# A change to a kernel

A Trainium2 kernel in Tile. Each change is traced through the code before it is run; then its result is given, and at the end why.

## The inputs

From the reference program:

~~~python
D_MODEL = 1024
BATCH = 1
SEQ = 256
DEPTH = 2
CHUNK = 64
D_POOL = D_MODEL // 4
POOL_WINDOWS = (2, 4, 8, 16)
N_POOL_GROUPS = len(POOL_WINDOWS)
POOL_GROUP = D_POOL // N_POOL_GROUPS
D_GMLP = 3 * D_MODEL // 8
GMLP_HEADS = 4
GMLP_HEAD_DIM = D_GMLP // GMLP_HEADS
GMLP_BLOCK = 128
D_CONV = D_MODEL - D_POOL - D_GMLP
CONV_WIDTH = 31
D_MIX = D_POOL + D_GMLP + D_CONV
D_IN = D_POOL + 2 * D_GMLP + 2 * D_CONV
D_FF = 2816
N_EXPERTS = 8
TOP_K = 2
D_FF_EXPERT = 3584
N_DENSE = (DEPTH + 1) // 2
N_MOE = DEPTH // 2
EPS = 1e-6
kernel_name = "hybrid_pool_gmlp_conv_moe_trunk"
_drawn_inputs = setup_inputs
def setup_inputs(seed: int = 0) -> dict:
    key = jax.random.key(seed)
    k = jax.random.split(key, 26)
    f32 = jnp.float32
    nrm = lambda kk, shape, s: jax.random.normal(kk, shape, f32) * s
    return {
        "x": nrm(k[0], (BATCH, SEQ, D_MODEL), 1.0),
        "norm1_g": 1.0 + nrm(k[1], (DEPTH, D_MODEL), 0.05),
        "w_in": nrm(k[2], (DEPTH, D_MODEL, D_IN), D_MODEL ** -0.5),
        "pool_w": nrm(k[3], (DEPTH, N_POOL_GROUPS, POOL_GROUP, POOL_GROUP), POOL_GROUP ** -0.5),
        "pool_scale": 1.0 + nrm(k[4], (DEPTH, D_POOL), 0.1),
        "gm_norm_g": 1.0 + nrm(k[5], (DEPTH, D_GMLP), 0.05),
        "gm_ws": nrm(k[6], (DEPTH, GMLP_HEADS, GMLP_BLOCK, GMLP_BLOCK), 0.5 * GMLP_BLOCK ** -0.5),
        "gm_b": 1.0 + nrm(k[7], (DEPTH, GMLP_HEADS, GMLP_BLOCK), 0.1),
        "conv_dw_w": nrm(k[8], (DEPTH, CONV_WIDTH, D_CONV), CONV_WIDTH ** -0.5),
        "conv_dw_b": nrm(k[9], (DEPTH, D_CONV), 0.02),
        "conv_ln_g": 1.0 + nrm(k[10], (DEPTH, D_CONV), 0.05),
        "conv_ln_b": nrm(k[11], (DEPTH, D_CONV), 0.02),
        "conv_pw_w": nrm(k[12], (DEPTH, D_CONV, D_CONV), D_CONV ** -0.5),
        "conv_pw_b": nrm(k[13], (DEPTH, D_CONV), 0.02),
        "w_out": nrm(k[14], (DEPTH, D_MIX, D_MODEL), D_MIX ** -0.5),
        "norm2_g": 1.0 + nrm(k[15], (DEPTH, D_MODEL), 0.05),
        "ffn_wg": nrm(k[16], (N_DENSE, D_MODEL, D_FF), D_MODEL ** -0.5),
        "ffn_wu": nrm(k[17], (N_DENSE, D_MODEL, D_FF), D_MODEL ** -0.5),
        "ffn_wd": nrm(k[18], (N_DENSE, D_FF, D_MODEL), D_FF ** -0.5),
        "moe_router": nrm(k[19], (N_MOE, D_MODEL, N_EXPERTS), D_MODEL ** -0.5),
        "moe_wg": nrm(k[20], (N_MOE, N_EXPERTS, D_MODEL, D_FF_EXPERT), D_MODEL ** -0.5),
        "moe_wu": nrm(k[21], (N_MOE, N_EXPERTS, D_MODEL, D_FF_EXPERT), D_MODEL ** -0.5),
        "moe_wd": nrm(k[22], (N_MOE, N_EXPERTS, D_FF_EXPERT, D_MODEL), D_FF_EXPERT ** -0.5),
        "final_g": 1.0 + nrm(k[23], (D_MODEL,), 0.05),
    }
def setup_inputs(seed=0):
    import zlib
    import numpy as np
    out = dict(_drawn_inputs(seed))
    spreads = {}
    factors = {}
    for name, (base, spread) in spreads.items():
        noise = np.random.default_rng([zlib.crc32(name.encode()), seed]).standard_normal(out[name].shape)
        drawn = base * np.exp(spread * noise) if base else spread * noise
        out[name] = __import__('jax').numpy.asarray(drawn.astype(out[name].dtype))
    for name, factor in factors.items():
        out[name] = (out[name] * factor).astype(out[name].dtype)
    return out
~~~

## The kernel

This version passes the check below. Parts that the changes do not touch are left out, as marked.

~~~python
from contextlib import ExitStack
import numpy as np
import concourse.bass as bass
import concourse.tile as tile
from concourse import mybir
from concourse._compat import with_exitstack
F32 = mybir.dt.float32
F32R = mybir.dt.float32r
I32 = mybir.dt.int32
AF = mybir.ActivationFunctionType
ALU = mybir.AluOpType
AX = mybir.AxisListType
P = 128
D = 1024
S = 256
NT = 2
DEPTH = 2
KD = D // P
DC = 384
NCT = DC // P
HEADS = 4
HD = DC // HEADS
CW = 31
DPOOL = 256
DFF = 2816
NFC = DFF // 256
E = 8
DFE = 3584
NEC = DFE // 512
EPS = 1e-6
QW = 1024
WINDOWS = (2, 4, 8, 16)
HALO = 16
GROUPS = (("c0", 256), ("c1", 256), ("c2", 256), ("a", DPOOL), ("v", DC), ("u", DC))
LOOKAHEAD = 4
RAW = 2048
NRAW = 14
POOLED = 'vvvppppppvppvvvvppvvpp'
ZQ = 3
NSIDE = 12
FILL = [(11, 0), (4, 0), (1, 0), (21, 0), (0, 0), (0, 0), (18, 7), (0, 13), (0, 3), (11, 13), (1, 0), (0, 0), (0, 0), (0, 0), (3, 0), (6, 0), (99, 99)]
PC_DW = 0
PC_DWB = PC_DW + NCT * CW
PC_LNG = PC_DWB + NCT
PC_LNB = PC_LNG + NCT
PC_PWB = PC_LNB + NCT
PC_PS = PC_PWB + NCT
PC_GMB = PC_PS + 2
PC_N = PC_GMB + HEADS
CC_ID = 0
CC_TRI = CC_ID + P
CC_IOTA = CC_TRI + P
CC_LT = CC_IOTA + P
CC_N = CC_LT + E * E
CM_F = 0
CM_H = CM_F + 4 * P
CM_P = CM_H + 4 * HALO
CM_N = CM_P + 4 * HALO
class Stream:
# ... lines 60 to 77 left out
    def loads(self, upto):
        while self.loaded < min(upto, len(self.pieces)):
            self.tiles[self.loaded] = self.load(self.pieces[self.loaded])
            self.loaded += 1
    def pump(self, ahead=LOOKAHEAD, pool=False):
        while self.cut < min(self.freed + ahead, len(self.units)):
            i, off, n, last, whole = self.units[self.cut]
            src = self.tiles[i][:, off:off + n]
            self.parts[self.cut] = src if whole else self.split(src, n, pool)
            self.cut += 1
            if last and not whole:
                self.loads(i + 1 + NRAW)
    def get(self):
        self.used += 1
        return self.parts.pop(self.used - 1)
    def done(self, pool=False):
        i, _, _, last, whole = self.units[self.freed]
        self.freed += 1
        if last and whole:
            self.loads(i + 1 + NRAW)
        self.pump(pool=pool)
@with_exitstack
def trunk_kernel(ctx, tc, x_in, w_in, w_out, ffn_gu, ffn_d, moe_g, moe_u, moe_d, router,
                 params, gains, gm_gain, gm_wsT, pool_w, conv_pw, consts, pool_m, out):
    nc = tc.nc
    PS = bass.MemoryType.PSUM
    con = ctx.enter_context(tc.tile_pool(name="con", bufs=1))
    raw = ctx.enter_context(tc.tile_pool(name="raw", bufs=NRAW))
    spl = ctx.enter_context(tc.tile_pool(name="spl", bufs=LOOKAHEAD))
    acc = ctx.enter_context(tc.tile_pool(name="acc", bufs=4, space=PS))
    gup = ctx.enter_context(tc.tile_pool(name="gup", bufs=2, space=PS))
    tpp = ctx.enter_context(tc.tile_pool(name="tpp", bufs=2, space=PS))
    wk = ctx.enter_context(tc.tile_pool(name="wk", bufs=2))
    hp = ctx.enter_context(tc.tile_pool(name="hp", bufs=1))
    ctx.enter_context(tc.manual_schedule())
    V, A, G, T = nc.vector, nc.scalar, nc.gpsimd, nc.tensor
    def load(src):
        w = raw.tile([P, RAW], F32, tag="raw", name="wraw")
        nc.sync.dma_start(out=w[:, :src.shape[1]], in_=src)
        return w
    def split(src, n, pool):
        hi = spl.tile([P, QW], F32R, tag="whi", name="whi")
        lo = spl.tile([P, QW], F32R, tag="wlo", name="wlo")
        A.activation(hi[:, :n], src, AF.Copy)
        (G if pool else V).tensor_tensor(out=lo[:, :n], in0=src, in1=hi[:, :n], op=ALU.subtract)
        return hi, lo
# ... lines 124 to 126 left out
        for _, width in GROUPS:
# ... lines 128 to 139 left out
    def expert_chunks(opening):
        ch = []
        last = E * NEC
        for i in range(last + 1):
            per = 1 if i >= last - 1 else 2
            if i < last:
                ch += [(w[i // NEC, i % NEC], [QW] * 4, bool(i) or w is moe_u or not opening, per) for w in (moe_g, moe_u)]
            if i:
                ch.append((moe_d[(i - 1) // NEC, (i - 1) % NEC], [QW] * 3 + [512] * 2 if i == last else [QW] * 4,
                           True, per))
        return ch
    W = Stream(load, split, chunks + expert_chunks(True))
    cst = con.tile([P, CC_N], F32, name="cst")
    A.dma_start(out=cst[:], in_=consts)
# ... lines 154 to 156 left out
    x = con.tile([P, NT, D], F32, name="x")
    def load_x(t):
        for hf in range(2):
            nc.sync.dma_start(out=x[:, t, hf * 512:(hf + 1) * 512],
                              in_=x_in[t * P:(t + 1) * P, hf * 512:(hf + 1) * 512])
    par = con.tile([P, DEPTH, PC_N], F32, name="par")
    mh = con.tile([P, 1], F32, name="mh")
    V.memset(mh[:], -0.5)
    one = con.tile([P, 1], F32, name="one")
    V.memset(one[:], 1.0)
    ones = one[:].broadcast_to([P, P])
    rt = con.tile([P, KD, E], F32, name="rt")
    sel = con.tile([P, NT, E], F32, name="sel")
    gate = con.tile([P, NT, E], F32, name="gate")
    pos = con.tile([P, NT, E], F32, name="pos")
    def split_x(ps, hi, lo):
        A.activation(hi, ps, AF.Copy)
        V.tensor_tensor(out=lo, in0=ps, in1=hi, op=ALU.subtract)
    def mm3(ps, xh, xl, wh, wl, start, stop):
        T.matmul(ps, xh, wh, start=start, stop=False)
        T.matmul(ps, xh, wl, start=False, stop=False)
        T.matmul(ps, xl, wh, start=False, stop=stop)
    def mm_halves(ps, xh, xl, w, k0, n):
        for kk in range(n):
            k = k0 + kk
            for hf in range(2):
                sl = slice(kk * 512 + hf * 256, kk * 512 + (hf + 1) * 256)
                o = ps[:, hf * 256:(hf + 1) * 256]
                T.matmul(o, xh[:, k, :], w[0][:, sl], start=(k == 0 and hf == 0), stop=False, skip_group_check=True)
                T.matmul(o, xh[:, k, :], w[1][:, sl], start=False, stop=False, skip_group_check=True)
                T.matmul(o, xl[:, k, :], w[0][:, sl], start=False, stop=(k == KD - 1), skip_group_check=True)
    def mm_unit(ps, xh, xl, w, k0, n, width, last=KD, started=False):
        for kk in range(n):
            sl = slice(kk * width, (kk + 1) * width)
            k = k0 + kk
            mm3(ps, xh[:, k, :], xl[:, k, :], w[0][:, sl], w[1][:, sl],
                k == 0 and not started, k == last - 1)
    def rsqrt(dst, src, scalar1, op0):
        V.tensor_scalar(out=dst, in0=src, scalar1=scalar1, scalar2=EPS, op0=op0, op1=ALU.add)
        G.tensor_tensor(out=dst, in0=dst, in1=mh[:], op=ALU.pow)
    def gain(i):
        g = wk.tile([P, D], F32, tag="gain", name="gain", bufs=2)
        nc.sync.dma_start(out=g[:], in_=gains[i:i + 1, :].broadcast_to([P, D]))
        return g
    def transposes(src, n):
        ps = tpp.tile([P, 4, P], F32, tag="tp", name="tps")
        for j in range(n):
            T.transpose(ps[:, j, :], src[:, j * P:(j + 1) * P], ident)
        return ps
    def rms_start(t, hold=None):
        hs = hold[0][t] if hold else [wk.tile([P, 512], F32, tag="h", name="h", bufs=3) for _ in range(2)]
        return hs, wk.tile([P, 2], F32, tag="ss", name="ss"), hold and hold[1]
    def rms_half(t, hf, state, add=None):
        hs, ss, g = state
        sl = slice(hf * 512, (hf + 1) * 512)
        xs = x[:, t, sl]
        if add is not None:
            V.tensor_tensor(out=xs, in0=add[:], in1=xs, op=ALU.add)
        if g:
            V.tensor_tensor(out=hs[hf][:], in0=xs, in1=g[:, sl], op=ALU.mult)
        A.activation(add[:] if g else hs[hf][:], xs, AF.Square, scale=1.0 / 32.0, accum_out=ss[:, hf:hf + 1])
    def rms_root(state):
        ss = state[1]
        rsqrt(ss[:, 0:1], ss[:, 0:1], ss[:, 1:2], ALU.add)
    def rms_end(t, g, state):
        hs, ss, left = state
        if left:
            return hs, ss
        for hf in range(2):
            sl = slice(hf * 512, (hf + 1) * 512)
            V.scalar_tensor_tensor(out=hs[hf][:], in0=x[:, t, sl], scalar=ss[:, 0:1], in1=g[:, sl],
                                   op0=ALU.mult, op1=ALU.mult)
        return hs
    def rms(t, g, add=None, hold=None):
        state = rms_start(t, hold)
        for hf in range(2):
            rms_half(t, hf, state, add and add[hf])
        rms_root(state)
        return rms_end(t, g, state)
    def across(name, t, shape=(KD, P), dtype=F32R):
        return hp.tile([P, *shape], dtype, tag="%s%d" % (name, t), name=name)
    def flipper():
        hh, hl = [None] * NT, [None] * NT
        def put(t, hs):
            hh[t], hl[t] = across("hh", t), across("hl", t)
            for q in range(2):
                ps = transposes(hs[q], 4)
                split_x(ps[:], hh[t][:, 4 * q:4 * q + 4, :], hl[t][:, 4 * q:4 * q + 4, :])
        return hh, hl, put
    def small_loads(l, mx, stage):
        if stage == 0:
            if l == 0:
                nc.sync.dma_start(out=par[:], in_=params)
            mx.gm_g = mx.pool.tile([P, DC], F32, name="gm_g")
            nc.sync.dma_start(out=mx.gm_g[:], in_=gm_gain[l:l + 1, :].broadcast_to([P, DC]))
            mx.wsT = mx.pool.tile([P, HEADS, P], F32, name="wsT")
            nc.sync.dma_start(out=mx.wsT[:], in_=gm_wsT[l])
        else:
            mx.cm = mx.pool.tile([P, CM_N], F32, name="cm")
            nc.sync.dma_start(out=mx.cm[:], in_=pool_m)
            mx.pbd = mx.pool.tile([P, 2, P], F32, name="pbd")
# ... lines 258 to 263 left out
    def mixing(l, mx, hh, hl, second):
        pool = mx.pool
        tmp = lambda name: wk.tile([P, 512], F32, tag="h", name=name, bufs=3)
        small = lambda name: pool.tile([P, S], F32, tag="th", name=name, bufs=3)
        cb = pool.tile([P, NCT, CW - 1 + S], F32, name="cb")
        mix_f = pool.tile([P, NT, 4, P], F32, name="mixf")
        banks = [gup.tile([P, 2, S], F32, tag="gu", name="ps_conv") for _ in range(2)]
        sums = [banks[c % 2][:, c // 2, :] for c in range(NCT)]
        part = pool.tile([P, S], F32, name="part")
        waiting, side = [], []
        plan = iter(FILL)
        def fill():
            n, m = next(plan)
            for f in side[:m]:
                f()
            del side[:m]
            while n and any(q for _, q in waiting):
                c, q = max(((c, q) for c, q in waiting if q), key=lambda w: (w[0] % 2 != fill.last, len(w[1])))
                fill.last = c % 2
                q.pop(0)()
                n -= 1
        fill.last = None
        turn = [0]
        def done():
            W.done(pool=POOLED[min(turn[0], len(POOLED) - 1)] == "p")
            turn[0] += 1
        def tap(c, k, n):
# ... lines 291 to 293 left out
            if k < n:
                if k == 0:
                    A.activation(part[:], i, AF.Identity, scale=wcol, bias=bias)
                else:
                    pt = pool.tile([P, S], F32, tag="pt", name="pt", bufs=3)
# ... lines 299 to 307 left out
        def conv(c, n=0):
            rest = [lambda k=k: tap(c, k, n) for k in range(n, CW)]
            side.extend(lambda k=k: tap(c, k, n) for k in range(n))
            if n:
                side.append(lambda: waiting.append((c, rest)))
            else:
                waiting.append((c, rest))
        def glu_a(ps):
            pv = ps[:].rearrange("p (t n) -> p t n", t=NT)
            th = small("th")
            tv = th[:].rearrange("p (t n) -> p t n", t=NT)
            A.activation(tv, pv[:, :, P:], AF.Tanh, scale=0.5)
            V.scalar_tensor_tensor(out=tv, in0=tv, scalar=1.0, in1=pv[:, :, :P], op0=ALU.add, op1=ALU.mult)
            return th
        def glu_b(c, th):
            ps = transposes(th, NT)
            A.activation(cb[:, c, CW - 1:], ps[:, :NT, :].rearrange("p t n -> p (t n)"), AF.Copy, scale=0.5)
        def narrow(ps, t):
            return ps[:, t * 256:(t + 1) * 256]
        G.memset(cb[:, :, :CW - 1], 0.0)
        pc = [acc.tile([P, 512], F32, tag="acc", name="ps_c") for _ in range(2)]
        us = [W.get() for _ in range(4)]
# ... lines 330 to 340 left out
        mx.pw = wk.tile([P, NCT, DC], F32, tag="gain", name="pw", bufs=2)
        nc.sync.dma_start(out=mx.pw[:], in_=conv_pw[l])
        ps = acc.tile([P, 512], F32, tag="acc", name="ps_c")
        us = [W.get() for _ in range(2)]
# ... lines 345 to 356 left out
        pa = acc.tile([P, 512], F32, tag="acc", name="ps_a")
        us = [W.get() for _ in range(2)]
# ... lines 359 to 369 left out
        pv = [acc.tile([P, 512], F32, tag="acc", name="ps_v") for _ in range(NT)]
# ... lines 371 to 385 left out
        for t in range(NT):
            v = tmp("vn")[:, :DC]
            ss = pool.tile([P, 1], F32, tag="ssv", name="ssv", bufs=2)
# ... lines 389 to 392 left out
        pu = [acc.tile([P, 512], F32, tag="acc", name="ps_u") for _ in range(NT)]
        pz = [None] * NT
        for q in range(4):
# ... lines 396 to 406 left out
            if q == ZQ:
                for t in range(NT):
                    pz[t] = acc.tile([P, 512], F32, tag="acc", name="ps_z")
# ... lines 410 to 421 left out
        po = [[acc.tile([P, 512], F32, tag="acc", name="ps_o") for _ in range(2)] for _ in range(NT)]
        def out_unit(q, hf):
            u = W.get()
            for t in range(NT):
                for kk in range(2):
                    T.matmul(po[t][hf][:], mix_f[:, t, 2 * q + kk, :], u[:, kk * 512:(kk + 1) * 512],
                             start=(q == 0 and kk == 0), stop=False)
            done()
# ... lines 430 to 447 left out
        us = [W.get() for _ in range(4)]
        def products(t, i):
            mm_unit(po[t][i // 2][:], mix[t][:, 0], mix[t][:, 1], us[i], 2 * (i % 2), 2, 512, started=True, last=4)
        return products, po
    def conv_a(t, cb):
        ps = tpp.tile([P, 4, P], F32, tag="tp", name="ps_ct")
        for c in range(NCT):
            T.transpose(ps[:, c, :], cb[:, c, CW - 1 + t * P:CW - 1 + (t + 1) * P], ident)
        return ps
    def conv_b(ps, mx, tmp):
        st = mx.pool.tile([P, 6], F32, tag="st", name="st", bufs=2)
        mv = mx.pool.tile([P, 2], F32, tag="mv", name="mv", bufs=2)
        pf = ps[:, :NCT, :].rearrange("p c s -> p (c s)")
        V.bn_stats(st[:], pf)
        V.bn_aggr(mv[:], st[:])
        V.tensor_scalar(out=mv[:, 1:2], in0=mv[:, 1:2], scalar1=EPS, scalar2=None, op0=ALU.add)
        G.tensor_tensor(out=mv[:, 1:2], in0=mv[:, 1:2], in1=mh[:], op=ALU.pow)
        xn = tmp("xn")[:, :DC]
        V.tensor_scalar(out=xn, in0=pf, scalar1=mv[:, 0:1], scalar2=mv[:, 1:2],
                        op0=ALU.subtract, op1=ALU.mult)
        return xn
    def conv_c(l, xn, tmp):
        ps = transposes(xn, NCT)
        sT = tmp("sT")[:, :DC]
        for c in range(NCT):
            A.activation(sT[:, c * P:(c + 1) * P], ps[:, c, :], AF.Silu,
                         scale=par[:, l, PC_LNG + c:PC_LNG + c + 1], bias=par[:, l, PC_LNB + c:PC_LNB + c + 1])
        return sT
    def conv_d(l, t, sT, pw, mix):
        ps = tpp.tile([P, 4, P], F32, tag="tp", name="pps")
        for d in range(NCT):
            for c in range(NCT):
                T.matmul(ps[:, d, :], pw[:, c, d * P:(d + 1) * P], sT[:, c * P:(c + 1) * P],
                         start=(c == 0), stop=(c == NCT - 1))
        for d in range(NCT):
            b = par[:, l, PC_PWB + d:PC_PWB + d + 1]
            A.activation(mix[:, 0, 1 + d, :], ps[:, d, :], AF.Identity, bias=b)
            V.scalar_tensor_tensor(out=mix[:, 1, 1 + d, :], in0=ps[:, d, :], scalar=b,
                                   in1=mix[:, 0, 1 + d, :], op0=ALU.add, op1=ALU.subtract)
    def pool_a(t, aS, cm, small):
        ps = tpp.tile([P, 512], F32, tag="tp", name="ps_m")
# ... lines 489 to 502 left out
    def pool_b(l, t, dT, pbd, mix_f):
        ps = tpp.tile([P, 512], F32, tag="tp", name="ps_b")
        for c in range(2):
            T.matmul(ps[:, c * P:(c + 1) * P], pbd[:, c, :], dT[:, c * P:(c + 1) * P], start=True, stop=True)
        for c in range(2):
            sc = par[:, l, PC_PS + c:PC_PS + c + 1]
            A.activation(mix_f[:, t, c, :], ps[:, c * P:(c + 1) * P], AF.Copy, scale=sc)
    def ffn(ff, hh, hl, second, g_next):
        y = []
        def swish(gu):
            s = ff.tile([P, 256], F32, tag="silu", name="silu", bufs=4)
            A.activation(s[:], gu[:, :256], AF.Silu)
            V.tensor_tensor(out=s[:], in0=s[:], in1=gu[:, 256:], op=ALU.mult)
            return s
        def flip_act(s):
            ah = ff.tile([P, 2, P], F32R, tag="ah", name="ah", bufs=4)
            al = ff.tile([P, 2, P], F32R, tag="al", name="al", bufs=4)
            ps = transposes(s, 2)
            split_x(ps[:, :2, :], ah[:], al[:])
            return ah, al
        def down(c, t, j, a, u):
            for hf in range(2):
                sl = slice(hf * 512, (hf + 1) * 512)
                mm3(y[t][hf][:], a[0][:, j, :], a[1][:, j, :], u[0][:, sl], u[1][:, sl],
                    c == 0 and j == 0, c == NFC - 1 and j == 1)
        act = None
        for c in range(NFC):
            if c:
                gu = [gup.tile([P, 512], F32, tag="gu", name="ps_gu") for _ in range(NT)]
            else:
                gu = [acc.tile([P, 512], F32, tag="acc", name="ps_gu0") for _ in range(NT)]
            held = c in (0, NFC - 1)
            us = []
            for q in range(4):
                us.append(W.get())
                for t in range(1 if held else NT):
                    if c == 0 and q == 3:
                        second()
                    mm_halves(gu[t], hh[t], hl[t], us[q], 2 * q, 2)
                if not held:
                    W.done()
                if c == 1 and q == 1:
                    act = [flip_act(s[t]) for t in range(NT)]
# ... lines 546 to 553 left out
            if c == 0:
                y += [[acc.tile([P, 512], F32, tag="acc", name="ffn_y") for _ in range(2)] for _ in range(NT)]
# ... lines 556 to 566 left out
        us = [W.get() for _ in range(4)]
        def products(t, i):
            if i == 2 and t == 0:
                last.append(flip_act(s[1]))
            down(NFC - 2 + i // 2, t, i % 2, (act if i < 2 else last)[t], us[i])
        return products, y
    def boundary(products, ps, g, put, early, hold=None):
        for i in range(4):
            products(0, i)
        hs0 = rms(0, g, ps[0], hold)
        state = None
        for i in range(4):
            if i == 3:
                put(0, hs0)
            products(1, i)
            if i < 2:
                W.done(pool=i == 1)
            if early and i == 2:
                state = rms_start(1, hold)
                rms_half(1, 0, state, ps[1][0])
        if not early:
            state = rms_start(1, hold)
            rms_half(1, 0, state, ps[1][0])
        rms_half(1, 1, state, ps[1][1])
        rms_root(state)
        W.done()
        hs1 = rms_end(1, g, state)
        W.done()
        return hs0, hs1
    lt = cst[:, CC_LT:CC_LT + E * E].rearrange("p (a b) -> p a b", a=E)
    def logits(t, hh, hl, rts):
        ps = acc.tile([P, 512], F32, tag="acc", name="ps_r")
        for k in range(KD):
            T.matmul(ps[:, :2 * E], hh[t][:, k, :], rts[:, k, :], start=(k == 0), stop=False)
            T.matmul(ps[:, :2 * E], hl[t][:, k, :], rts[:, k, :], start=False, stop=(k == KD - 1))
        return ps
    def choose(t, ps, ss, mo):
        L = mo.tile([P, E], F32, tag="L", name="L", bufs=2)
        A.activation(L[:], ps[:, E:2 * E], AF.Copy)
        V.tensor_tensor(out=L[:], in0=ps[:, :E], in1=L[:], op=ALU.add)
        V.tensor_scalar(out=L[:], in0=L[:], scalar1=ss, scalar2=None, op0=ALU.mult)
        La = L[:].unsqueeze(2).broadcast_to([P, E, E])
        Lb = L[:].unsqueeze(1).broadcast_to([P, E, E])
        gt = mo.tile([P, E, E], F32, tag="gt", name="gt")
        eq = mo.tile([P, E, E], F32, tag="eq", name="eq")
        V.tensor_tensor(out=eq[:], in0=Lb, in1=La, op=ALU.is_equal)
        V.tensor_tensor(out=gt[:], in0=Lb, in1=La, op=ALU.is_gt)
        V.tensor_tensor(out=eq[:], in0=eq[:], in1=lt, op=ALU.mult)
        V.tensor_tensor(out=gt[:], in0=gt[:], in1=eq[:], op=ALU.add)
        rank = mo.tile([P, E], F32, tag="rank", name="rank", bufs=2)
        V.tensor_reduce(out=rank[:], in_=gt[:], axis=AX.X, op=ALU.add)
        V.tensor_scalar(out=sel[:, t, :], in0=rank[:], scalar1=2.0, scalar2=None, op0=ALU.is_lt)
        return L
    def places(t):
        ps = acc.tile([P, 512], F32, tag="acc", name="ps_p")
        T.matmul(ps[:, :E], tri, sel[:, t, :], start=True, stop=(t == 0))
        if t:
            T.matmul(ps[:, :E], ones, sel[:, 0, :], start=False, stop=True)
        V.scalar_tensor_tensor(out=pos[:, t, :], in0=ps[:, :E], scalar=1.0, in1=sel[:, t, :],
                               op0=ALU.add, op1=ALU.mult)
    def weigh_a(t, L, mo):
        sv = mo.tile([P, E], F32, tag="sv", name="sv", bufs=2)
        vs = mo.tile([P, 1], F32, tag="vs", name="vs", bufs=2)
        V.tensor_tensor(out=sv[:], in0=sel[:, t, :], in1=L[:], op=ALU.mult)
        V.tensor_reduce(out=vs[:], in_=sv[:], axis=AX.X, op=ALU.add)
        V.tensor_scalar(out=vs[:], in0=vs[:], scalar1=-0.5, scalar2=None, op0=ALU.mult)
        return sv, vs
    def weigh_b(t, L, sv, vs):
        A.activation(sv[:], L[:], AF.Tanh, bias=vs[:])
    def weigh_c(t, sv):
        V.tensor_scalar(out=sv[:], in0=sv[:], scalar1=0.5, scalar2=0.5, op0=ALU.mult, op1=ALU.add)
        V.tensor_tensor(out=gate[:, t, :], in0=sv[:], in1=sel[:, t, :], op=ALU.mult)
    def overflow(mo):
        ps = tpp.tile([P, 512], F32, tag="tp", name="ps_n")
        for t in range(NT):
            T.matmul(ps[:, :E], ones, sel[:, t, :], start=(t == 0), stop=(t == NT - 1))
        most = mo.tile([P, 1], F32, name="most")
        V.tensor_reduce(out=most[:], in_=ps[:, :E], axis=AX.X, op=ALU.max)
        mosti = mo.tile([P, 1], I32, name="mosti")
        V.tensor_copy(mosti[:], most[:])
        return mosti
    def experts(mo, tok, W, gf, rest=None, opening=None):
        xe = {}
        def gather(e):
            Sg = wk.tile([P, NT, P], F32, tag="h", name="Sg", bufs=3)
            for t in range(NT):
                V.tensor_scalar(out=Sg[:, t, :], in0=iota1, scalar1=pos[:, t, e:e + 1],
                                scalar2=None, op0=ALU.is_equal)
            yield
            xs = across("hh", e % 2, dtype=F32)
            for q in range(2):
                ps = tpp.tile([P, 4, P], F32, tag="tp", name="ps_x")
                for kk in range(4):
                    k = 4 * q + kk
                    for t in range(NT):
                        T.matmul(ps[:, kk, :], tok[:, t, k * P:(k + 1) * P], Sg[:, t, :],
                                 start=(t == 0), stop=(t == NT - 1))
                (A.activation if q else V.tensor_copy)(xs[:, 4 * q:4 * q + 4, :], ps[:], *([AF.Copy] if q else []))
                yield
            ST = mo.tile([P, NT, P], F32R, tag="ST", name="ST", bufs=2)
            ps = tpp.tile([P, NT, P], F32, tag="tp", name="ps_s")
            for t in range(NT):
                T.transpose(ps[:, t, :], Sg[:, t, :], ident)
            A.activation(ST[:], ps[:], AF.Copy)
            xe[e] = (xs, None, ST, Sg)
            yield
        def down_half(c, j, hf, u, ah, y):
            sl = slice(hf * 512, (hf + 1) * 512)
            for r in range(0, P, 32):
                T.matmul(y[hf][r:r + 32, :], ah[:, j, r:r + 32], u[:, sl],
                         start=(c == 0 and j == 0), stop=(c == NEC - 1 and j == 3))
        def rows(ps, xs, w, k0, i):
            for kk in range(2):
                k = k0 + kk
                for n0, n in ((0, 512),) if i == 0 else ((0, 256), (256, 256)):
                    for r in (0, 64):
                        T.matmul(ps[r:r + 64, n0:n0 + n], xs[:, k, r:r + 64], w[:, kk * 512 + n0:kk * 512 + n0 + n],
                                 start=(k == 0 and n0 == 0), stop=(k == KD - 1), skip_group_check=True)
        def cut_y(y, hf):
            yh = wk.tile([P, 512], F32R, tag="h", name="yh", bufs=3)
            if hf:
                yl = mo.tile([P, 512], F32R, tag="yl", name="yl")
            else:
                yl = wk.tile([P, 512], F32R, tag="h", name="yl", bufs=3)
            split_x(y[hf][:], yh[:], yl[:])
            return yh, yl
        def combine(e, hf, yh, yl, after=None):
            ST = xe[e][2]
            for t in range(NT):
                ps = tpp.tile([P, 512], F32, tag="tp", name="ps_y")
                T.matmul(ps[:], ST[:, t, :], yh[:], start=True, stop=False)
                T.matmul(ps[:], ST[:, t, :], yl[:], start=False, stop=True)
                xs = x[:, t, hf * 512:(hf + 1) * 512]
                V.scalar_tensor_tensor(out=xs, in0=ps[:], scalar=gate[:, t, e:e + 1], in1=xs,
                                       op0=ALU.mult, op1=ALU.add)
                if after:
                    after(t, hf)
        pend = None
        late, flip = [], []
        opened = opening(gather(0)) if opening else list(gather(0))
        for e in range(E):
            coming = gather(e + 1) if e + 1 < E else iter(())
            for c in range(NEC):
                xs = xe[e][0]
                ps = []
                s = mo.tile([P, 512], F32, tag="silu2", name="silu2", bufs=1)
                for i in range(2):
                    ps.append(gup.tile([P, 512], F32, tag="gu", name="ps_gu"))
                    if opening and e + c + i == 0:
                        for t in range(NT):
                            T.matmul(ps[0][:], xe[0][3][:, t, :], opened[t][:], start=(t == 0), stop=(t == NT - 1))
                        A.activation(s[:], ps[0][:], AF.Copy)
                        continue
                    for q in range(4):
                        rows(ps[i], xs, W.get(), 2 * q, i)
                        W.done()
                        if i == 0 and q == 1 and flip:
                            flip.pop()()
                        if i == 0 and q in (1, 3) and late:
                            combine(*late.pop(0))
                    if i == 0:
                        A.activation(s[:], ps[0][:], AF.Silu)
                V.tensor_tensor(out=s[:], in0=s[:], in1=ps[1][:], op=ALU.mult)
                steps = [None] * 4
                if pend:
                    def step(j, pend=pend):
                        _, pc, ah, y = pend
                        u = W.get()
                        for hf in range(2):
                            down_half(pc, j, hf, u, ah, y)
                        W.done()
                    steps = [lambda j=j: step(j) for j in range(4)]
                if pend:
                    for f in steps:
                        f()
                    if pend[1] == NEC - 1:
                        late = [(pend[0], hf) + cut_y(pend[3], hf) for hf in range(2)]
                if c > 1:
                    next(coming, None)
                if c == 0:
                    y = [acc.tile([P, 512], F32, tag="acc", name="ps_ye") for _ in range(2)]
                ah = mo.tile([P, 4, P], F32, tag="eah", name="eah")
                def turn(s=s, ah=ah):
                    tp = transposes(s, 4)
                    A.activation(ah[:, :2, :], tp[:, :2, :], AF.Copy)
                    V.tensor_copy(ah[:, 2:, :], tp[:, 2:, :])
# ... lines 753 to 756 left out
                if rest and c > 1:
                    next(rest, None)
                pend = (e, c, ah, y)
        cut = []
        for j in range(4):
            for hf in range(2):
                if j == 3 or hf == 0:
                    u, at = W.get(), 0
                for r in range(0, P, 32):
                    T.matmul(y[hf][r:r + 32, :], ah[:, j, r:r + 32], u[:, at:at + 512], start=False, stop=(j == 3))
                at = 512
                if j == 3 or hf:
                    W.done()
                if j == 3:
                    cut.append(cut_y(y, hf))
        tags = ("silu2", "eah")
        spare = [None, [mo.tile([P, 512], F32, tag=tag, name="hx") for tag in tags]], None
        states = [rms_start(0), rms_start(1, spare)]
        for hf in range(2):
            combine(E - 1, hf, *cut[hf], after=lambda t, hf: rms_half(t, hf, states[t]))
        for t in range(NT):
            rms_root(states[t])
            for hf, h in enumerate(rms_end(t, gf, states[t])):
                nc.sync.dma_start(out=out[t * P:(t + 1) * P, hf * 512:(hf + 1) * 512], in_=h[:])
# ... lines 781 to 785 left out
    mix_ctx = tc.tile_pool(name="mx0", bufs=1)
# ... lines 787 to 793 left out
    hh, hl, put = flipper()
    hs0 = rms(0, g)
    W.pump(1, pool=True)
# ... lines 797 to 799 left out
    for hf in range(2):
# ... lines 801 to 805 left out
    gf = gain(DEPTH)
    products, ps = mixing(0, mx, hh, hl, lambda: put(1, hs1))
    hh, hl, put = flipper()
    hs0, hs1 = boundary(products, ps, gf, put, True)
    mix_ctx.__exit__(None, None, None)
    with tc.tile_pool(name="ff", bufs=2) as ff:
        g = gain(1)
        products, ps = ffn(ff, hh, hl, lambda: put(1, hs1), g)
        nc.sync.dma_start(out=rt[:], in_=router)
        hh, hl, put = flipper()
        hs0, hs1 = boundary(products, ps, g, put, False)
    mix_ctx = tc.tile_pool(name="mx1", bufs=1)
# ... lines 818 to 821 left out
    gf = gain(DEPTH + 1)
    products, ps = mixing(1, mx, hh, hl, lambda: put(1, hs1))
    mix_ctx.__exit__(None, None, None)
    mo = ctx.enter_context(tc.tile_pool(name="mo", bufs=1))
    tok = mo.tile([P, NT, D], F32, name="tok")
    hold = [[tok[:, t, hf * 512:(hf + 1) * 512] for hf in range(2)] for t in range(NT)], gf
    rts = mo.tile([P, KD, 2 * E], F32R, name="rts")
    split_x(rt[:], rts[:, :, :E], rts[:, :, E:])
    Ls, most = [None] * NT, []
    hh, hl, put = flipper()
    (hs0, ss0), (hs1, ss1) = boundary(products, ps, gf, lambda t, hs: put(t, hs[0]), True, hold=hold)
    gf = gain(2 * DEPTH)
    def opening(coming):
        hs, ss = (hs0, hs1), (ss0[:, 0:1], ss1[:, 0:1])
        def route(t):
            Ls[t] = choose(t, logits(t, hh, hl, rts), ss[t], mo)
        def scale(t):
            for h in hs[t]:
                A.activation(h[:], h[:], AF.Copy, scale=ss[t])
        between = {(0, 0): (put, 1, hs1), (0, 1): (scale, 0), (0, 2): (route, 0), (0, 3): (route, 1),
                   (1, 0): (scale, 1), (1, 1): (places, 0), (1, 2): (places, 1), (1, 3): (next, coming)}
        us = [W.get() for _ in range(4)]
        s = []
        for t in range(NT):
            ps = gup.tile([P, 512], F32, tag="gu", name="ps_gu0")
# ... lines 847 to 853 left out
            s.append(wk.tile([P, 512], F32, tag="h", name="s", bufs=3))
# ... lines 855 to 857 left out
    def rest():
        most.append(overflow(mo))
        yield
        sv = [weigh_a(t, Ls[t], mo) for t in range(NT)]
        yield
        for t in range(NT):
            weigh_b(t, Ls[t], *sv[t])
        yield
        for t in range(NT):
            weigh_c(t, sv[t][0])
        yield
    experts(mo, tok, W, gf, rest(), opening)
    over = nc.values_load(most[0][0:1, 0:1], min_val=0, max_val=S)
    with tc.If(over > P):
        V.tensor_scalar(out=pos[:], in0=pos[:], scalar1=-float(P), scalar2=None, op0=ALU.add)
        W2 = Stream(load, split, expert_chunks(False))
# ... lines 874 to 876 left out
def _kxn(w, kt):
    k, n = w.shape
    return w.reshape(kt, P, n).transpose(1, 0, 2)
def _blocks(w):
    *outer, p, n = w.shape
    return np.moveaxis(w.reshape(*outer, p, n // RAW, RAW), -2, -3)
def _consts():
    c = np.zeros((P, CC_N), np.float32)
    i = np.arange(P)
    c[:, CC_ID:CC_ID + P] = np.eye(P)
    c[:, CC_TRI:CC_TRI + P] = i[:, None] < i[None, :]
    c[:, CC_IOTA:CC_IOTA + P] = i[None, :] + 1
    a = np.arange(E)
    c[:, CC_LT:CC_LT + E * E] = (a[None, :] < a[:, None]).reshape(-1)
    return c
def _pool_matrices():
    c = np.zeros((P, CM_N), np.float32)
    i = np.arange(P)
    d = i[None, :] - i[:, None]
    for g, w in enumerate(WINDOWS):
        inside = (d >= 0) & (d < w)
        c[:, CM_F + g * P:CM_F + (g + 1) * P] = inside / np.float32(w) - (d == 0)
        c[:, CM_H + g * HALO:CM_H + (g + 1) * HALO] = (
            inside / np.minimum(i[None, :] + 1, w).astype(np.float32) - (d == 0))[:, :HALO]
        dp = d[:, :HALO] + P
        c[:, CM_P + g * HALO:CM_P + (g + 1) * HALO] = ((dp >= 0) & (dp < w)) / np.float32(w)
    return c
# ... lines 904 to 942 left out
def kernel(**inputs):
# ... lines 944 to 947 left out
    for name, a in _layout(inputs).items():
        arrays[f"in_{name}_dram"] = a
        args.append(nc.dram_tensor(f"in_{name}_dram", a.shape, mybir.dt.from_np(a.dtype), kind="ExternalInput").ap())
    args.append(nc.dram_tensor("out_0_dram", (S, D), F32, kind="ExternalOutput").ap())
# ... lines 952 to 956 left out
~~~

## The check

Each version is built for the chip and then run in the instruction-level simulator with its race detector on. The run must end, and the outputs must be finite and agree with the reference within bounds. A version can fail by a data race, a semaphore race, a deadlock, NaN or inf, wrong values, a read of memory that it has not written, or a refusal by the build. The simulator fills memory that was never written with NaN and refuses most reads of bytes that still belong to an earlier tile. Tile gives a tile its slot at its first write; tiles of one tag take their slots in the order in which the code first writes them, while other ready work may be reordered; a deadlock over slots is found when the kernel is built.

## Change 1, to the kernel above

~~~diff
--- before.py
+++ after.py
@@ -11,6 +11,7 @@
 ALU = mybir.AluOpType
 AX = mybir.AxisListType
 P = 128
+HALF = 64
 D = 1024
 S = 256
 NT = 2
@@ -143,7 +144,8 @@
         for i in range(last + 1):
             per = 1 if i >= last - 1 else 2
             if i < last:
-                ch += [(w[i // NEC, i % NEC], [QW] * 4, bool(i) or w is moe_u or not opening, per) for w in (moe_g, moe_u)]
+                ch += [(w[i // NEC, i % NEC], [QW] * 4, bool(i) or w is moe_u or not opening, per)
+                       for w in (moe_g, moe_u)]
             if i:
                 ch.append((moe_d[(i - 1) // NEC, (i - 1) % NEC], [QW] * 3 + [512] * 2 if i == last else [QW] * 4,
                            True, per))
@@ -176,15 +178,6 @@
         T.matmul(ps, xh, wh, start=start, stop=False)
         T.matmul(ps, xh, wl, start=False, stop=False)
         T.matmul(ps, xl, wh, start=False, stop=stop)
-    def mm_halves(ps, xh, xl, w, k0, n):
-        for kk in range(n):
-            k = k0 + kk
-            for hf in range(2):
-                sl = slice(kk * 512 + hf * 256, kk * 512 + (hf + 1) * 256)
-                o = ps[:, hf * 256:(hf + 1) * 256]
-                T.matmul(o, xh[:, k, :], w[0][:, sl], start=(k == 0 and hf == 0), stop=False, skip_group_check=True)
-                T.matmul(o, xh[:, k, :], w[1][:, sl], start=False, stop=False, skip_group_check=True)
-                T.matmul(o, xl[:, k, :], w[0][:, sl], start=False, stop=(k == KD - 1), skip_group_check=True)
     def mm_unit(ps, xh, xl, w, k0, n, width, last=KD, started=False):
         for kk in range(n):
             sl = slice(kk * width, (kk + 1) * width)
@@ -538,7 +531,7 @@
                 for t in range(1 if held else NT):
                     if c == 0 and q == 3:
                         second()
-                    mm_halves(gu[t], hh[t], hl[t], us[q], 2 * q, 2)
+                    mm_unit(gu[t][:], hh[t], hl[t], us[q], 2 * q, 2, 512)
                 if not held:
                     W.done()
                 if c == 1 and q == 1:
@@ -636,17 +629,19 @@
     def weigh_c(t, sv):
         V.tensor_scalar(out=sv[:], in0=sv[:], scalar1=0.5, scalar2=0.5, op0=ALU.mult, op1=ALU.add)
         V.tensor_tensor(out=gate[:, t, :], in0=sv[:], in1=sel[:, t, :], op=ALU.mult)
-    def overflow(mo):
-        ps = tpp.tile([P, 512], F32, tag="tp", name="ps_n")
+    def count(mo):
+        ps = acc.tile([P, 512], F32, tag="acc", name="ps_n")
         for t in range(NT):
             T.matmul(ps[:, :E], ones, sel[:, t, :], start=(t == 0), stop=(t == NT - 1))
+        many = mo.tile([P, E], I32, name="many")
+        V.tensor_scalar(out=many[:], in0=ps[:, :E], scalar1=HALF + 0.5, scalar2=None, op0=ALU.is_gt)
         most = mo.tile([P, 1], F32, name="most")
         V.tensor_reduce(out=most[:], in_=ps[:, :E], axis=AX.X, op=ALU.max)
         mosti = mo.tile([P, 1], I32, name="mosti")
         V.tensor_copy(mosti[:], most[:])
-        return mosti
-    def experts(mo, tok, W, gf, rest=None, opening=None):
-        xe = {}
+        return many, mosti
+    def experts(mo, tok, W, gf, rest=None, opening=None, many=None):
+        xe, index = {}, {}
         def gather(e):
             Sg = wk.tile([P, NT, P], F32, tag="h", name="Sg", bufs=3)
             for t in range(NT):
@@ -661,41 +656,62 @@
                     for t in range(NT):
                         T.matmul(ps[:, kk, :], tok[:, t, k * P:(k + 1) * P], Sg[:, t, :],
                                  start=(t == 0), stop=(t == NT - 1))
-                (A.activation if q else V.tensor_copy)(xs[:, 4 * q:4 * q + 4, :], ps[:], *([AF.Copy] if q else []))
+                if q:
+                    A.activation(xs[:, 4:, :], ps[:], AF.Copy)
+                else:
+                    V.tensor_copy(xs[:, :4, :], ps[:])
                 yield
-            ST = mo.tile([P, NT, P], F32R, tag="ST", name="ST", bufs=2)
+            ST = mo.tile([P, NT, P], F32, tag="ST", name="ST", bufs=2)
             ps = tpp.tile([P, NT, P], F32, tag="tp", name="ps_s")
             for t in range(NT):
                 T.transpose(ps[:, t, :], Sg[:, t, :], ident)
             A.activation(ST[:], ps[:], AF.Copy)
-            xe[e] = (xs, None, ST, Sg)
+            xe[e] = (xs, ST, Sg)
             yield
-        def down_half(c, j, hf, u, ah, y):
-            sl = slice(hf * 512, (hf + 1) * 512)
-            for r in range(0, P, 32):
-                T.matmul(y[hf][r:r + 32, :], ah[:, j, r:r + 32], u[:, sl],
-                         start=(c == 0 and j == 0), stop=(c == NEC - 1 and j == 3))
-        def rows(ps, xs, w, k0, i):
-            for kk in range(2):
-                k = k0 + kk
-                for n0, n in ((0, 512),) if i == 0 else ((0, 256), (256, 256)):
-                    for r in (0, 64):
-                        T.matmul(ps[r:r + 64, n0:n0 + n], xs[:, k, r:r + 64], w[:, kk * 512 + n0:kk * 512 + n0 + n],
-                                 start=(k == 0 and n0 == 0), stop=(k == KD - 1), skip_group_check=True)
+        def where(e, few, more):
+            if many is None:
+                more()
+                return
+            if e not in index:
+                index[e] = T.value_load(many[0][0:1, e:e + 1], min_val=0, max_val=1)
+            for arm in tc.Switch({mybir.EngineType.PE: index[e]}, 2):
+                (more if arm else few)()
+        def nothing():
+            pass
+        def pair(ps, left, right, half, start, stop):
+            for r in range(2):
+                T.matmul(ps[HALF * r:HALF * (r + 1), 256 * half:256 * (half + 1)], left, right[:, 256 * r:256 * (r + 1)],
+                         start=start and not half, stop=stop, skip_group_check=True)
+        def up(e, ps, us):
+            xs = xe[e][0]
+            def part(half):
+                for k in range(KD):
+                    pair(ps, xs[:, k, HALF * half:HALF * (half + 1)], us[k // 2][:, k % 2 * 512:(k % 2 + 1) * 512], half,
+                         k == 0, k == KD - 1)
+            part(0)
+            where(e, nothing, lambda: part(1))
+        def down(c, ah, y, us, half, js, hfs):
+            for j in js:
+                for hf in hfs:
+                    left = ah[:, 2 * half + j % 2, HALF * (j // 2):HALF * (j // 2 + 1)]
+                    pair(y[hf], left, us[j][:, hf * 512:(hf + 1) * 512], half, c == 0 and j == 0, c == NEC - 1 and j == 3)
         def cut_y(y, hf):
-            yh = wk.tile([P, 512], F32R, tag="h", name="yh", bufs=3)
-            if hf:
-                yl = mo.tile([P, 512], F32R, tag="yl", name="yl")
-            else:
-                yl = wk.tile([P, 512], F32R, tag="h", name="yl", bufs=3)
-            split_x(y[hf][:], yh[:], yl[:])
-            return yh, yl
-        def combine(e, hf, yh, yl, after=None):
-            ST = xe[e][2]
+            ys = wk.tile([P, 512], F32, tag="h", name="ys", bufs=3)
+            for half in range(2):
+                for r in range(2):
+                    o = ys[HALF * half:HALF * (half + 1), 256 * r:256 * (r + 1)]
+                    i = y[hf][HALF * r:HALF * (r + 1), 256 * half:256 * (half + 1)]
+                    if r:
+                        A.activation(o, i, AF.Copy)
+                    else:
+                        V.tensor_copy(o, i)
+            return ys
+        def combine(e, hf, ys, after=None):
+            ST = xe[e][1]
             for t in range(NT):
                 ps = tpp.tile([P, 512], F32, tag="tp", name="ps_y")
-                T.matmul(ps[:], ST[:, t, :], yh[:], start=True, stop=False)
-                T.matmul(ps[:], ST[:, t, :], yl[:], start=False, stop=True)
+                where(e, lambda: T.matmul(ps[:], ST[:HALF, t, :], ys[:HALF, :], start=True, stop=True),
+                      lambda: T.matmul(ps[:], ST[:, t, :], ys[:], start=True, stop=True))
                 xs = x[:, t, hf * 512:(hf + 1) * 512]
                 V.scalar_tensor_tensor(out=xs, in0=ps[:], scalar=gate[:, t, e:e + 1], in1=xs,
                                        op0=ALU.mult, op1=ALU.add)
@@ -707,45 +723,42 @@
         for e in range(E):
             coming = gather(e + 1) if e + 1 < E else iter(())
             for c in range(NEC):
-                xs = xe[e][0]
                 ps = []
                 s = mo.tile([P, 512], F32, tag="silu2", name="silu2", bufs=1)
                 for i in range(2):
                     ps.append(gup.tile([P, 512], F32, tag="gu", name="ps_gu"))
                     if opening and e + c + i == 0:
-                        for t in range(NT):
-                            T.matmul(ps[0][:], xe[0][3][:, t, :], opened[t][:], start=(t == 0), stop=(t == NT - 1))
+                        for half in range(2):
+                            for t in range(NT):
+                                pair(ps[0], xe[0][2][:, t, HALF * half:HALF * (half + 1)], opened[t], half,
+                                     t == 0, t == NT - 1)
                         A.activation(s[:], ps[0][:], AF.Copy)
                         continue
+                    us = [W.get() for _ in range(4)]
+                    up(e, ps[i], us)
                     for q in range(4):
-                        rows(ps[i], xs, W.get(), 2 * q, i)
                         W.done()
-                        if i == 0 and q == 1 and flip:
-                            flip.pop()()
-                        if i == 0 and q in (1, 3) and late:
+                    if i == 0 and flip:
+                        flip.pop()()
+                    if i == 0:
+                        while late:
                             combine(*late.pop(0))
-                    if i == 0:
                         A.activation(s[:], ps[0][:], AF.Silu)
                 V.tensor_tensor(out=s[:], in0=s[:], in1=ps[1][:], op=ALU.mult)
-                steps = [None] * 4
                 if pend:
-                    def step(j, pend=pend):
-                        _, pc, ah, y = pend
-                        u = W.get()
-                        for hf in range(2):
-                            down_half(pc, j, hf, u, ah, y)
+                    pe, pc, ah, py = pend
+                    us = [W.get() for _ in range(4)]
+                    down(pc, ah, py, us, 0, range(4), range(2))
+                    where(pe, nothing, lambda: down(pc, ah, py, us, 1, range(4), range(2)))
+                    for q in range(4):
                         W.done()
-                    steps = [lambda j=j: step(j) for j in range(4)]
-                if pend:
-                    for f in steps:
-                        f()
-                    if pend[1] == NEC - 1:
-                        late = [(pend[0], hf) + cut_y(pend[3], hf) for hf in range(2)]
+                    if pc == NEC - 1:
+                        late = [(pe, hf, cut_y(py, hf)) for hf in range(2)]
                 if c > 1:
                     next(coming, None)
                 if c == 0:
                     y = [acc.tile([P, 512], F32, tag="acc", name="ps_ye") for _ in range(2)]
-                ah = mo.tile([P, 4, P], F32, tag="eah", name="eah")
+                ah = mo.tile([P, 4, P], F32, tag="eah", name="eah", bufs=2)
                 def turn(s=s, ah=ah):
                     tp = transposes(s, 4)
                     A.activation(ah[:, :2, :], tp[:, :2, :], AF.Copy)
@@ -758,22 +771,27 @@
                     next(rest, None)
                 pend = (e, c, ah, y)
         cut = []
-        for j in range(4):
-            for hf in range(2):
-                if j == 3 or hf == 0:
-                    u, at = W.get(), 0
-                for r in range(0, P, 32):
-                    T.matmul(y[hf][r:r + 32, :], ah[:, j, r:r + 32], u[:, at:at + 512], start=False, stop=(j == 3))
-                at = 512
-                if j == 3 or hf:
-                    W.done()
-                if j == 3:
-                    cut.append(cut_y(y, hf))
-        tags = ("silu2", "eah")
-        spare = [None, [mo.tile([P, 512], F32, tag=tag, name="hx") for tag in tags]], None
+        W.pump(5)
+        us = [W.get() for _ in range(3)]
+        down(NEC - 1, ah, y, us, 0, range(3), range(2))
+        for hf in range(2):
+            w3 = W.get()
+            us = us[:3] + [w3 if hf == 0 else None]
+            full = lambda j: us[j][:, hf * 512:(hf + 1) * 512] if j < 3 else w3
+            def part(half, js):
+                for j in js:
+                    left = ah[:, 2 * half + j % 2, HALF * (j // 2):HALF * (j // 2 + 1)]
+                    pair(y[hf], left, full(j), half, False, j == 3)
+            part(0, [3])
+            where(E - 1, nothing, lambda: part(1, range(4)))
+            cut.append(cut_y(y, hf))
+        for _ in range(5):
+            W.done()
+        tags = (("silu2", 1), ("eah", 2))
+        spare = [None, [mo.tile([P, 512], F32, tag=tag, name="hx", bufs=n) for tag, n in tags]], None
         states = [rms_start(0), rms_start(1, spare)]
         for hf in range(2):
-            combine(E - 1, hf, *cut[hf], after=lambda t, hf: rms_half(t, hf, states[t]))
+            combine(E - 1, hf, cut[hf], after=lambda t, hf: rms_half(t, hf, states[t]))
         for t in range(NT):
             rms_root(states[t])
             for hf, h in enumerate(rms_end(t, gf, states[t])):
@@ -827,7 +845,7 @@
     hold = [[tok[:, t, hf * 512:(hf + 1) * 512] for hf in range(2)] for t in range(NT)], gf
     rts = mo.tile([P, KD, 2 * E], F32R, name="rts")
     split_x(rt[:], rts[:, :, :E], rts[:, :, E:])
-    Ls, most = [None] * NT, []
+    Ls, counts = [None] * NT, []
     hh, hl, put = flipper()
     (hs0, ss0), (hs1, ss1) = boundary(products, ps, gf, lambda t, hs: put(t, hs[0]), True, hold=hold)
     gf = gain(2 * DEPTH)
@@ -838,8 +856,11 @@
         def scale(t):
             for h in hs[t]:
                 A.activation(h[:], h[:], AF.Copy, scale=ss[t])
+        def counted(coming):
+            next(coming)
+            counts.extend(count(mo))
         between = {(0, 0): (put, 1, hs1), (0, 1): (scale, 0), (0, 2): (route, 0), (0, 3): (route, 1),
-                   (1, 0): (scale, 1), (1, 1): (places, 0), (1, 2): (places, 1), (1, 3): (next, coming)}
+                   (1, 0): (scale, 1), (1, 1): (places, 0), (1, 2): (places, 1), (1, 3): (counted, coming)}
         us = [W.get() for _ in range(4)]
         s = []
         for t in range(NT):
@@ -856,8 +877,6 @@
         list(coming)
         return s
     def rest():
-        most.append(overflow(mo))
-        yield
         sv = [weigh_a(t, Ls[t], mo) for t in range(NT)]
         yield
         for t in range(NT):
@@ -866,8 +885,8 @@
         for t in range(NT):
             weigh_c(t, sv[t][0])
         yield
-    experts(mo, tok, W, gf, rest(), opening)
-    over = nc.values_load(most[0][0:1, 0:1], min_val=0, max_val=S)
+    experts(mo, tok, W, gf, rest(), opening, counts)
+    over = nc.values_load(counts[1][0:1, 0:1], min_val=0, max_val=S)
     with tc.If(over > P):
         V.tensor_scalar(out=pos[:], in0=pos[:], scalar1=-float(P), scalar2=None, op0=ALU.add)
         W2 = Stream(load, split, expert_chunks(False))
~~~

### Trace

**1. Hunks in order.**
- `HALF = 64` is added, a line is wrapped, and `mm_halves` is removed.
- `ffn` now calls `mm_unit(gu[t][:], ..., 2 * q, 2, 512)` on `gu`/`acc` banks.
- `overflow` becomes `count`: a tile of tag "acc", plus `many` [128, 8] I32, `most` and `mosti`.
- `gather`: `ST` becomes F32, and `xe[e]` becomes `(xs, ST, Sg)`.
- `where`: `T.value_load` and `tc.Switch` on PE. `pair`, `up` and `down` write 64x256 quarters of banks "gu" and "acc".
- `cut_y`: one F32 `ys` of tag "h". `combine`: one matmul in one of two arms.
- The `experts` loop takes four units at once, and `eah` gets two slots. The tail uses `W.pump(5)` and five dones.
- `opening` calls `counted`; `rest` loses a step; `over` reads `counts[1]`.

**2. ffn products.** `mm_unit` at k=0 starts on the whole 512-column bank, then adds `xh*wl` and `xl*wh`. The slice `kk * 512` is the same as the removed `kk * 512 + hf * 256` pair joined together. The last trip, k=7, equals `last - 1` and stops. The three products are unchanged, and 512 fp32 fill exactly one 2 KiB bank. Equivalent.

**3. Is `counts` filled before it is read?** `many=counts` is an empty list when it is passed. `opened = opening(gather(0))` runs before the expert loop, and within it (1, 3) does `counts.extend(count(mo))`. The first `where` comes later, at e=0, c=0, i=1. `sel` for both t is set at (0, 2) and (0, 3). `many[0][0:1, e:e+1]` is therefore the I32 comparison result, 0 or 1, with a writer. `counts[1]` is `mosti`. Closed, apart from the printed gap inside `opening`.

**4. Written-bits in `pair`.** For half 0, k=0: r=0 starts on partitions 0-63, columns 0-255, and r=1 starts on partitions 64-127. The Trainium skill's PSUM page says a first matmul clears the bits of the whole bank over the quadrants it writes. Both column halves are thus cleared, and half 1 with `start=start and not half` false overwrites first and adds afterwards. The two r values sit in different quadrants, so neither clears the other. In `down`, half 0 runs c==0, j==0 with start for each bank; half 1 follows, never starting. Sound when both halves run.

**5. Layout.** `up` puts partition 64r + token, column 256*half + f. Transposed block j belongs to half j//2. `left = ah[:, 2 * half + j % 2, 64 * (j // 2):...]`: for j=3, half 0, this is block 1, columns 64-127, i.e. features 256+128..511, matching weight rows of unit 3. `cut_y` moves columns 256r of each half back in order. The arithmetic is correct for real tokens. `is_gt` 64.5 against an integer count is right too: a count of at most 64 fits slots 0-63.

**6. What does the `few` arm leave in the gate/up bank?** `up` calls `part(0)`, then `where(e, nothing, lambda: part(1))`. With `index[e]` equal to 0, PE runs `nothing`, and columns 256-511 of `ps[i]` receive no write. The next readers are `A.activation(s[:], ps[0][:], AF.Silu)` and `V.tensor_tensor(out=s[:], in0=s[:], in1=ps[1][:], op=ALU.mult)`. Both are outside the switch and both cover all 512 columns. No memset of a "gu" tile stands between; the hunk prints that span whole.

**7. Which bytes are those?** Tag "gu" has two slots, reused by every chunk. The new tile claims its slot with its first write, in columns 0-255. Columns 256-511 hold whatever the tile two allocations earlier left there: finite bytes of `ps_gu`, or of an earlier owner. They belong to an earlier tile, and the read takes them under the new tile's name. The check states that most such reads are refused.

**8. Can every expert take the `more` arm, avoiding this?** `sel` marks rank < 2 and ties are broken through `lt`, so each of 256 tokens picks exactly two experts: 512 in all. `many` = 1 for all eight needs at least 8 x 65 = 520. Hence at least one expert has a count of at most 64 on any input. The condition is reached every run, and with a mean of 64 probably by several experts. If expert 0 is such, the first read is already at c=0, i=1: its `ps[0]` is fully written by the opening's two halves, but `ps[1]` is not.

**9. Same pattern in `y`.** `down(..., 1, ...)` is also under `where`, so `y[hf][:, 256:512]` stays unwritten for that expert. `cut_y` reads `y[hf][HALF * r:..., 256 * half:...]` for half 1 unconditionally. This is a second read of the same kind, in an "acc" slot. Numerically neither matters: the `few` arm of `combine` uses `ys[:HALF]` only, and transposed blocks 2 and 3 feed only half 1. So wrong values would not follow; the objection is to the read itself.

**10. Slots and units.** Tag "h" has three slots. At the end, two `ys` plus `hs[0]` of t=0 fill them; `hs[1]` is first written after hf=0's combines free `ys` 0. No cycle. The last chunk has units of 1024 x 3 and 512 x 2; `W.pump(5)` makes five available, the gets number 3 + 2, the dones five. `Stream.__init__` is left out, so the split of pieces cannot be counted further. `eah` adds 2 KiB per partition, and the `yl` of `mo` gives back 2 KiB.

**11. Operand legality.** All of `pair`'s operands are F32, and outputs start at partition 0 or 64, which are valid column tiles. `cut_y` copies 64 partitions between 0 and 64 starts, with PSUM in and SBUF out, on V and A. `T.value_load` and `tc.Switch` on PE alone under `manual_schedule` rest on the builder; the Trainium skill does not say. That leaves some chance of a build refusal or a synchronisation fault instead.

**12. Forecast.** The strongest finding is the full-width read of a half-written `ps_gu` bank whenever an expert has at most 64 tokens, which counting makes unavoidable. The half-1 `y` read in `cut_y` comes after it. Expected first failure: a refused read of PSUM bytes still belonging to an earlier tile. A builder objection to the PE switch ranks behind it.

Verdict before the run: it reads memory that it has not written, or goes out of bounds (chance of passing: 19 in 100).

### Result

The version read memory that it had not written, or went out of bounds.

~~~text
RuntimeError: Attempt to read data for psum tensor ps_gu_3504 (id: 138) accessed memory that's potentially conflicting with
  - ps_gu0_3419 (line 867, id: 130)
~~~

## Trying a fix

Steps 6 to 8 found this fault. `ps_gu_3504` is `ps[1]` at e=0, c=0, whose columns 256-511 still belong to `ps_gu0_3419`, the opening's tile of tag "gu" (line 867). Step 9's `y` banks need the same cure: one unconditional half-1 product, run last.

~~~diff
--- before.py
+++ after.py
@@ -685,10 +685,11 @@
         def up(e, ps, us):
             xs = xe[e][0]
-            def part(half):
-                for k in range(KD):
+            def part(half, ks):
+                for k in ks:
                     pair(ps, xs[:, k, HALF * half:HALF * (half + 1)], us[k // 2][:, k % 2 * 512:(k % 2 + 1) * 512], half,
                          k == 0, k == KD - 1)
-            part(0)
-            where(e, nothing, lambda: part(1))
+            part(0, range(KD))
+            where(e, nothing, lambda: part(1, range(KD - 1)))
+            part(1, [KD - 1])
         def down(c, ah, y, us, half, js, hfs):
             for j in js:
@@ -750,5 +751,7 @@
                     us = [W.get() for _ in range(4)]
                     down(pc, ah, py, us, 0, range(4), range(2))
-                    where(pe, nothing, lambda: down(pc, ah, py, us, 1, range(4), range(2)))
+                    held = 3 if pc == NEC - 1 else 4
+                    where(pe, nothing, lambda: down(pc, ah, py, us, 1, range(held), range(2)))
+                    down(pc, ah, py, us, 1, range(held, 4), range(2))
                     for q in range(4):
                         W.done()
@@ -784,5 +787,6 @@
                     pair(y[hf], left, full(j), half, False, j == 3)
             part(0, [3])
-            where(E - 1, nothing, lambda: part(1, range(4)))
+            where(E - 1, nothing, lambda: part(1, range(3)))
+            part(1, [3])
             cut.append(cut_y(y, hf))
         for _ in range(5):
~~~

Half 0 clears the whole bank's bits, so the product left outside the switch overwrites when the `few` arm ran and adds when the `more` arm ran. For at most 64 tokens its left operand is zero, so it writes finite zeros, and it carries the stop in both cases. No tile or unit is added. The remaining risk is a synchronisation fault around the PE-only switch, which the first failure would have hidden. Chance of passing: 68 in 100.

The patched version passed the check.

The run bears out the `up` hunk's cause and shows no fault behind it; the patched version was not run on a chip. It cures the fault that the check reported: every column read is now written. By the code it changes no output, since the columns it fills with zeros for a sparse expert never reached one. The two `y` hunks were never tested alone. Given up is part of the skipping: for a sparse expert, PE still runs one of eight half-1 steps per `up` call and the last `j` of its last chunk. `combine` needs no mending, since both arms write all 512 columns.

## Why change 1 failed

The rule is the check's: most reads of bytes that still belong to an earlier tile are refused, even where no result depends on their values. Claiming a slot by a first write to columns 0-255 does not make the other columns written. Before the change, `rows` wrote all columns of this `ps[1]` outside any branch.

By the code a chip would likely compute correctly (not run): stale columns feed only transposed blocks 2 and 3, used by half 1 alone, and `combine`'s `few` arm reads `ys[:HALF]`.

The trace in hindsight. Steps 6 and 7 decided it: an empty arm, a full-width read, two "gu" slots. Step 8 adds that 8 x 65 = 520 exceeds 512, so some expert always takes that arm; recounted, it holds. Step 9's half-1 read of `y` was never reached by the failing run; the patched version mends it too, so no run shows it by itself. Step 11's doubt is settled: `T.value_load` and `tc.Switch` got past the build, and the patched version ran to its end with them. Step 10's unit count rests on the left-out `Stream.__init__` and step 3 on the left-out part of `opening`; the pass agrees with both.

To carry over. When a write to a tile, in PSUM or SBUF, moves under a runtime branch, check that on every arm that can run, the writes of the arm and those outside the branch together cover all bytes that later reads on that path take, and count whether the sparse arm can be avoided by any input.
